# A change to a kernel

A Trainium2 kernel in raw Bass. Each change is traced through the code before it is run; then its result is given, and at the end why.

## The inputs

From the reference program:

~~~python
D_MODEL = 1024
BATCH = 1
SEQ = 256
DEPTH = 1
HEAD_DIM = 64
N_NSA_HEADS = 8
N_NSA_KV = 2
NSA_REP = N_NSA_HEADS // N_NSA_KV
N_FOX_HEADS = 4
N_SB_HEADS = 4
D_NSA = N_NSA_HEADS * HEAD_DIM
D_FOX = N_FOX_HEADS * HEAD_DIM
D_SB = N_SB_HEADS * HEAD_DIM
D_MIX = D_NSA + D_FOX + D_SB
N_NSA_BRANCH = 3
CMP_LEN = 32
CMP_STRIDE = 16
CMP_HIDDEN = 128
SEL_LEN = 64
SEL_TOPK = 16
WINDOW = 512
Q_BLOCK = 128
N_EXPERTS = 32
TOP_K = 4
D_EXPERT = D_MODEL
SWIGLU_LIMIT = 7.0
SWIGLU_ALPHA = 1.702
MOE_BLOCK = 256
DEEPNORM_ALPHA = (2 * DEPTH) ** 0.25
DEEPNORM_BETA = (8 * DEPTH) ** -0.25
LN_EPS = 1e-5
RMS_EPS = 1e-6
NEG_INF = -1e30
FORGET_BIAS_INIT = 3.0
COL_NSA_Q = D_NSA
COL_NSA_KV = N_NSA_BRANCH * 2 * N_NSA_KV * HEAD_DIM
COL_NSA_GATE = N_NSA_BRANCH * N_NSA_HEADS
COL_FOX_QKV = 3 * D_FOX
COL_FOX_F = N_FOX_HEADS
COL_SB_QKV = 3 * D_SB
OFF_NSA_KV = COL_NSA_Q
OFF_NSA_GATE = OFF_NSA_KV + COL_NSA_KV
OFF_FOX_QKV = OFF_NSA_GATE + COL_NSA_GATE
F32 = jnp.float32
~~~

The reference program's inputs, by name, type and shape:

~~~text
x: float32 [1, 256, 1024]
w_in: float32 [1, 1024, 2844]
b_in: float32 [1, 2844]
cmp_pos_k: float32 [1, 32, 64]
cmp_pos_v: float32 [1, 32, 64]
cmp_w1_k: float32 [1, 2048, 128]
cmp_w2_k: float32 [1, 128, 64]
cmp_w1_v: float32 [1, 2048, 128]
cmp_w2_v: float32 [1, 128, 64]
g_out: float32 [1, 1024]
w_out: float32 [1, 1024, 1024]
ln1_g: float32 [1, 1024]
ln1_b: float32 [1, 1024]
router_w: float32 [1, 1024, 32]
router_b: float32 [1, 32]
w_gate_up: float32 [1, 32, 1024, 2048]
b_gate_up: float32 [1, 32, 2048]
w_down: float32 [1, 32, 1024, 1024]
b_down: float32 [1, 32, 1024]
ln2_g: float32 [1, 1024]
ln2_b: float32 [1, 1024]
~~~

## The kernel

This version passes the check below. Parts that the changes do not touch are left out, as marked.

~~~python
from contextlib import ExitStack
import concourse.bass as bass
from concourse import mybir
ALU = mybir.AluOpType
ACT = mybir.ActivationFunctionType
AX = mybir.AxisListType
F32 = mybir.dt.float32
BF16 = mybir.dt.bfloat16
U32 = mybir.dt.uint32
I32 = mybir.dt.int32
P = 128
TOKENS = 256
TB = TOKENS // P
D = 1024
KT = D // P
DH = 64
CMP_LEN, CMP_STRIDE, CMP_BLOCKS = 32, 16, 16
N_EXPERTS = 32
TOP_K = 4
PAIRS = N_EXPERTS // 2
SLOTS = 64
XSLOTS = 32
MAX_EXTRA = (TOKENS - SLOTS) // XSLOTS
EXPERTS_PADDED = N_EXPERTS + 2
GU_CHUNKS = 4
DN_CHUNKS = 4
ALPHA = 2.0 ** 0.25
SCALE = DH ** -0.5
LN_EPS, RMS_EPS = 1e-5, 1e-6
# ... lines 30 to 40 left out
def hybrid_layer(nc, x, w_in, b_in, pos_k, pos_v, w1_k, w2_k, w1_v, w2_v, g_out, w_out, ln1_g, ln1_b,
                 router_w, router_b, w_gu, b_gu, w_dn, b_dn, ln2_g, ln2_b, out):
    with ExitStack() as ctx:
# ... lines 44 to 47 left out
        GU = KT * 2 * D
        WB = sb("WB", 2 * GU + KT * D)
        reg_b, reg_a, reg_dn = WB[:, 0:GU], WB[:, GU:2 * GU], WB[:, 2 * GU:2 * GU + KT * D]
        gu_slot = [reg_a.rearrange("p (k n) -> p k n", k=KT), reg_b.rearrange("p (k n) -> p k n", k=KT)]
        dn_slot = reg_dn.rearrange("p (k n) -> p k n", k=KT)
# ... lines 53 to 65 left out
        def carver(region):
            at = [0]
            def take(cols, **shape):
                a = region[:, at[0]:at[0] + cols]
                at[0] += cols
                if shape:
                    names = " ".join(shape)
                    a = a.rearrange(f"p ({names}) -> p {names}", **shape)
                return a
            return take
        X = sb("X", TB * D)
        x_sb = X[:, :].rearrange("p (b d) -> p b d", b=TB)
# ... lines 78 to 81 left out
        take = carver(S2[:, :])
# ... lines 83 to 88 left out
        take = carver(S2[:, KT * TOKENS:])
# ... lines 90 to 92 left out
        take = carver(S2[:, :])
        xg = take(KT * 2 * SLOTS, k=KT, s=2 * SLOTS)
# ... lines 95 to 97 left out
        actT = take(512, c=4, s=P)
        ysb = take(1024, n=2, d=512)
        actTx = take(256, c=4, s=2 * XSLOTS)
        act_x = yx = take(512)
        xgx = yx[:, 0:KT * XSLOTS].rearrange("p (k s) -> p k s", k=KT)
        CTx = take(TB * P, b=TB, t=P)
        ohwx = take(TB * P, b=TB, s=P)
        ohx = take(TB * XSLOTS, b=TB, s=XSLOTS)
        ohw = take(TB * P, b=TB, s=P)
        CT = take(TB * P, b=TB, t=P)
# ... lines 108 to 114 stand in the diff
        iota_s = take(SLOTS)
        pidx = take(SLOTS)
        posm = take(EXPERTS_PADDED * TB, e=EXPERTS_PADDED, b=TB)
        wts = take(EXPERTS_PADDED * TB, e=EXPERTS_PADDED, b=TB)
        lg = take(TB * N_EXPERTS, b=TB, e=N_EXPERTS)
# ... lines 120 to 122 left out
        st = take(TB * 12 + 4 * TB)
# ... lines 124 to 132 left out
        before = take(2 * P)
# ... lines 134 to 137 left out
        take = carver(reg_b)
# ... lines 139 to 145 left out
        take = carver(reg_b[:, QUARTER:])
# ... lines 147 to 156 left out
        take = carver(reg_b[:, QUARTER:QUARTER + 4096])
# ... lines 158 to 160 left out
        take = carver(reg_b[:, QUARTER + 4096:QUARTER + 4096 + 4 * 288])
# ... lines 162 to 164 left out
        take = carver(reg_b[:, kv2_at:QUARTER])
# ... lines 166 to 169 left out
        take = carver(S2[:, 5888:])
# ... lines 171 to 177 left out
        take = carver(reg_a[:, 0:GU // 2])
# ... lines 179 to 182 left out
        sp = [take(768) for _ in range(2)]
# ... lines 184 to 186 left out
        take = take_b
# ... lines 188 to 191 left out
        mx = [take(4) for _ in range(3)]
        nmx = [take(4) for _ in range(3)]
        sm = [take(4) for _ in range(3)]
        rr = [take(4) for _ in range(3)]
# ... lines 196 to 201 left out
        csm = take(16)
        ones1 = take(1)
        PB = [ctx.enter_context(nc.psum_tensor(f"PB{i}", [P, 512], F32)) for i in range(8)]
        names = """x_in smalls rows_ld rows_ps bv_ld w1ld wo_ld ln_ld ln2_ld bdn_ld bgu_ld cst zer xt_ps xt_sb proj
# ... lines 206 to 214 stand in the diff
        s_dnl = [[sem(f"s_dnl{e}{c}") for c in range(DN_CHUNKS)] for e in range(2)]
        block = ctx.enter_context(nc.Block())
        feat = [("kc", C_KC, 0), ("vc", C_VC, 0), ("ks", C_KS, 1), ("kw", C_KW, 1),
                ("q0", 0, 2), ("q1", 1, 2), ("q2", 2, 2), ("q3", 3, 2),
# ... lines 219 to 254 left out
            def link(ins):
                n[0] += 1
                ins.then_inc(s[name], 1)
                eng.wait_ge(s[name], n[0])
            return link
        @block.sync
        def _(sp_):
            sp = sp_
            sp.dma_start(x_sb, x[0].rearrange("(b p) d -> p b d", p=P)).then_inc(s["x_in"], 16)
# ... lines 264 to 284 left out
            dn_v = w_dn[0].rearrange("e (k p) n -> e p k n", p=P)
            def load_gu(i, par, c):
                kk = KT // GU_CHUNKS
                src = gu_v[2 * i + par] if isinstance(i, int) else gu_v[bass.ds(2 * i + par, 1)].rearrange("e p k n -> (e p) k n")
                sp.dma_start(gu_slot[par][:, kk * c:kk * c + kk, :], src[:, kk * c:kk * c + kk, :]).then_inc(s_gul[par][c], 16)
            def load_dn(i, par, c):
                kk = KT // DN_CHUNKS
                src = dn_v[2 * i + par] if isinstance(i, int) else dn_v[bass.ds(2 * i + par, 1)].rearrange("e p k n -> (e p) k n")
                sp.dma_start(dn_slot[:, kk * c:kk * c + kk, :], src[:, kk * c:kk * c + kk, :]).then_inc(s_dnl[par][c], 16)
# ... lines 294 to 296 left out
            def use_by_extra_blocks(c):
                return sp.snap(sp.snap(xcount, min_val=0, max_val=96) * 4 + (c + 1), min_val=1, max_val=4 * 97)
# ... lines 299 to 310 left out
            for t, src in ((lng, ln1_g), (lnb, ln1_b)):
                sp.dma_start(t, src[0:1, :].broadcast_to([P, D])).then_inc(s["ln_ld"], 16)
# ... lines 313 to 326 left out
            for c in range(DN_CHUNKS):
                load_dn(0, 0, c)
            sp.wait_ge(s["nx_ok"], 1)
            with sp.Fori(0, PAIRS - 1) as i:
                for par in range(2):
                    count_extra_blocks(2 * i + par)
                    for c in range(GU_CHUNKS):
                        xc = use_by_extra_blocks(c)
                        sp.wait_ge(s["guc"], i * (2 * GU_CHUNKS) + (par * GU_CHUNKS + c + 1))
                        sp.wait_ge(s["xguc"], xc)
                        load_gu(i + 1, par, c)
                    for c in range(DN_CHUNKS):
                        xc = use_by_extra_blocks(c)
                        sp.wait_ge(s["dn_used"], i * (2 * DN_CHUNKS) + (par * DN_CHUNKS + c + 1))
# ... lines 341 to 359 stand in the diff
            sel_op = pool.affine_select
            link(pool.memset(ident, 0.0))
            sel_op(out=ident, in_=ident, compare_op=ALU.not_equal, fill=1.0, base=0, pattern=[[-1, P]],
                   channel_multiplier=1).then_inc(s["cst"], 1)
# ... lines 364 to 383 left out
            pool.tensor_scalar(pidx[32:64, :], pidx[32:64, :], -32.0, None, ALU.add).then_inc(s["tables"], 1)
# ... lines 385 to 412 left out
            pool.tensor_scalar(y, x_sb, ALPHA, None, ALU.mult).then_inc(s["xa"], 1)
            for j in range(2):
# ... lines 415 to 417 left out
                pool.tensor_tensor(zm[j], zc[j], strict_add, ALU.add).then_inc(s["zmk"], 1)
# ... lines 419 to 422 left out
            def reciprocal_deviation(n):
                pool.wait_ge(s["lnstat"], n + 1)
                o = 24 + 4 * (n % 2)
# ... lines 426 to 433 stand in the diff
        def _(act):
            link = chain(act, "a_self")
            for dst, src in ((w2sb[:, 0:DH], w2_k[0]), (w2sb[:, DH:2 * DH], w2_v[0]),
                             (rb, router_b[0:1, :].broadcast_to([P, N_EXPERTS]))):
                act.dma_start(dst, src).then_inc(s["smalls"], 16)
            for b in (1, 3):
                act.wait_ge(s["xt_ps"], b + 1)
                act.activation(xT[:, 2 * b:2 * b + 2, :].rearrange("p k t -> p (k t)"), PB[b][:, :], ACT.Copy)\
# ... lines 442 to 479 left out
            def pta(u):
# ... lines 481 to 483 left out
                act.activation(PT[u % 2][:, 0:384], PB[4][:, 0:384], ACT.Copy).then_inc(s["pta"], 1)
            def squares(i):
# ... lines 486 to 494 left out
                act.activation(oT[:, i, :], ps, ACT.Copy, scale=cols[:, G_OUT_COL + i:G_OUT_COL + i + 1]).then_inc(s["oscaled"], 1)
            for t in range(NSA + 3):
                if t < NSA:
                    exps(t)
                if t == 1:
                    act.wait_ge(s["pct"], 1)
                    act.activation(PcT, PB[5][:, 0:256], ACT.Copy).then_inc(s["pct_sb"], 1)
# ... lines 502 to 532 left out
            act.dma_start(bgu[32:32 + N_EXPERTS, 0:D], b_gu[0][:, D:2 * D]).then_inc(s["bgu_ld"], 16)
            for b in range(TB):
                for h in range(2):
                    act.wait_ge(s["x1t"], 2 * b + h + 1)
                    act.activation(x1T[:, 4 * h:4 * h + 4, P * b:P * b + P],
                                   PB[x1t_bank(b, h)][:, :].rearrange("p (k t) -> p k t", k=4), ACT.Copy)\
# ... lines 539 to 546 stand in the diff
            def slots_to_sbuf(h, bank, n):
                act.wait_ge(s["ga"], n)
                act.activation(xg[:, 4 * h:4 * h + 4, :].rearrange("p k s -> p (k s)"), PB[bank][:, :], ACT.Copy)\
                   .then_inc(s["xg_ok"], 1)
# ... lines 551 to 554 left out
            def extra_slots():
                act.reg_add(xcount, xcount, 1)
                xc = act.snap(xcount, min_val=1, max_val=96)
                act.wait_ge(s["xga"], xc)
                act.activation(yx[:, 0:KT * XSLOTS], PB[4][:, 0:KT * XSLOTS], ACT.Copy).then_inc(s["xxg"], 1)
# ... lines 560 to 562 left out
            def extra_act_copy():
                xc = act.snap(xcount, min_val=1, max_val=96)
                act.wait_ge(s["xct"], xc)
                act.activation(CTx[:, :, :].rearrange("p b t -> p (b t)"), PB[7][:, 0:256], ACT.Copy)\
                   .then_inc(s["xctd"], 1)
                act.wait_ge(s["xat"], xc)
                act.activation(actTx[:, :, :].rearrange("p c s -> p (c s)"), PB[6][:, 0:256], ACT.Copy)\
                   .then_inc(s["xactT"], 1)
            def extra_outputs():
                act.wait_ge(s["xdnc"], act.snap(act.snap(xcount, min_val=0, max_val=96) * 4 + DN_CHUNKS, min_val=1, max_val=4 * 97))
                act.activation(yx, PB[6][:, :], ACT.Copy).then_inc(s["xyd"], 1)
            def sigmoid(n):
                act.wait_ge(s["g_ok"], n)
                act.activation(act_sb, gt, ACT.Sigmoid, scale=SWIGLU_ALPHA).then_inc(s["sig"], 1)
            def act_columns(bank, n):
                act.wait_ge(s["at"], n)
                act.activation(actT[:, :, :].rearrange("p c s -> p (c s)"), PB[bank][:, :], ACT.Copy)\
# ... lines 580 to 586 stand in the diff
                act.wait_ge(s["dn_used"], n * DN_CHUNKS)
                act.activation(ysb[64 * e:64 * e + 64, 1, :], PB[7][64:128, :], ACT.Copy).then_inc(s["ysb_ok"], 1)
            def extra_blocks(t):
                n = act.value_load(nx[0:1, t:t + 1] if isinstance(t, int) else nx[0:1, bass.ds(t, 1)], min_val=0,
                                   max_val=MAX_EXTRA)
                with act.If(n > 0):
                    with act.Fori(0, n):
                        extra_slots()
                        extra_sigmoid()
                        extra_act_copy()
# ... lines 597 to 606 stand in the diff
            extra_blocks(0)
            with act.Fori(0, PAIRS - 1) as i:
                sigmoid(2 * i + 2)
                slots_to_sbuf(0, 6, 2 * i + 3)
                slots_to_sbuf(1, 4, 2 * i + 4)
                expert_output(0, 2 * i + 1)
                act_columns(6, 2 * i + 2)
                extra_blocks(2 * i + 1)
                sigmoid(2 * i + 3)
                expert_output(1, 2 * i + 2)
# ... lines 617 to 627 stand in the diff
            def mm(o, l, r, start, stop):
                return mm_(o, l, r, start=start, stop=stop, skip_group_check=True)
            pe.wait_ge(s["x_in"], 16)
            pe.wait_ge(s["cst"], 1)
            for b4 in range(4):
                for k in (2 * b4, 2 * b4 + 1):
                    for b in range(TB):
                        ins = tr(PB[b4][:, (k % 2) * 256 + P * b:(k % 2) * 256 + P * b + P],
                                 x_sb[:, b, P * k:P * k + P], ident)
                ins.then_inc(s["xt_ps"], 1)
            pe.wait_ge(s["rows_ld"], 16 * 8)
            tr(PB[7][:, 0:N_ROWS], rows[0:N_ROWS, :], ident[0:N_ROWS, 0:N_ROWS]).then_inc(s["rows_ps"], 1)
            pe.wait_ge(s["xt_sb"], 4)
            def project(n):
# ... lines 642 to 650 left out
                for k in range(KT):
# ... lines 652 to 660 left out
                    else:
                        c, w_, _, _ = toks[base]
# ... lines 663 to 678 left out
            tr(PB[5][:, 0:64], hx[0:64, :], ident[0:64, 0:64]).then_inc(s["hidt"], 1)
# ... lines 680 to 704 left out
            def transposes(u):
                pe.wait_ge(s["scaled"], u + 1)
                l = L[u % 3]
                for h in range(2):
# ... lines 709 to 716 left out
                    tr(PB[4 + h][:, 256:384], l[:, 384 + 256 * h:512 + 256 * h], ident).then_inc(s["pts"], 1)
# ... lines 718 to 793 left out
            def out_project(n):
                g, b, h = op_order[n]
                bank = PB[op_bank[n]]
# ... lines 797 to 842 left out
            pe.wait_ge(s["foldok"], 1)
            for b in range(TB):
                for h in range(2):
                    pe.wait_ge(s["x1ok"], 2 * b + h + 1)
                    if b == 1 and h == 0:
                        pe.wait_ge(s["ymix"], 12)
                    for k in range(4):
                        ins = tr(PB[x1t_bank(b, h)][:, P * k:P * k + P],
# ... lines 851 to 856 stand in the diff
                for k in range(KT):
                    if k % 4 == 0:
                        pe.wait_ge(s["x1tsb"], 2 * b + k // 4 + 1)
                    q = 32 * (k % 4)
                    ins = mm(PB[b][q:q + 32, 0:P], rw[:, k, :], x1T[:, k, P * b:P * b + P], k < 4, k >= 4)
                ins.then_inc(s["lgp"], 1)
                pe.wait_ge(s["lgc"], b + 1)
                mm(PB[b][:, 256:256 + N_EXPERTS], lgT[:, b, :], fold, True, True).then_inc(s["lgt"], 1)
            pe.wait_ge(s["route"], 1)
# ... lines 866 to 868 left out
            pe.wait_ge(s["route"], 2)
            mm(PB[2][:, 32:64], before[:, 0:P], msk[:, 1, :], False, False)
            mm(PB[2][:, 64:96], before[:, P:256], msk[:, 1, :], False, True).then_inc(s["cntp"], 1)
            acc = lambda b, h: PB[2 * b + h]
            def gather(h, bank):
# ... lines 874 to 877 left out
                ins.then_inc(s["ga"], 1)
            def combine():
                for b in range(TB):
                    for h in range(2):
                        ins = mm(acc(b, h)[:, :], CT[:, b, :], ysb[:, h, :], False, False)
                ins.then_inc(s["comb"], 1)
            def gate_up_chunk(c, e):
                for k in range(2 * c, 2 * c + 2):
                    for n in range(4):
                        ins = mm(PB[4 + n // 2][64 * (n % 2):64 * (n % 2) + 64, :], xg[:, k, 64 * e:64 * e + 64],
                                 gu_slot[e][:, k, 512 * n:512 * n + 512], k == 0, False)
                return ins
# ... lines 890 to 895 left out
            def gate_up_bias(e):
                for n in range(4):
                    r = 32 * (n // 2)
                    ins = mm(PB[4 + n // 2][64 * (n % 2):64 * (n % 2) + 64, :], sel[r:r + 32, e, :],
                             bgu[r:r + 32, 512 * (n % 2):512 * (n % 2) + 512], False, True)
                return ins
# ... lines 902 to 906 left out
            def gate_up(e, loaded, n):
                for c in range(GU_CHUNKS):
                    pe.wait_ge(s_gul[e][c], 16 * loaded)
                    gate_up_chunk(c, e).then_inc(s["guc"], 1)
                pe.wait_ge(s["oht"], n)
                gate_up_bias(e).then_inc(s["gu"], 1)
# ... lines 913 to 925 left out
            def down(e, loaded, n, first=False):
                pe.wait_ge(s["actT"], n)
                if not first:
                    pe.wait_ge(s["ysb_ok"], n)
                    pe.wait_ge(s["ysb_dv"], n - 1)
                for c in range(DN_CHUNKS):
                    pe.wait_ge(s_dnl[e][c], 16 * loaded)
                    down_chunk(c).then_inc(s["dn_used"], 1)
# ... lines 934 to 938 left out
            def weight_transposes():
                for b in range(TB):
                    ins = tr(PB[6][:, P * b:P * b + P], ohw[:, b, :], ident)
                ins.then_inc(s["ct"], 1)
            pe.wait_ge(s["ohs"], 1)
            gather(0, 6)
            gather(1, 7)
            def clear_outputs():
                pe.wait_ge(s["ctxz"], 1)
                pe.wait_ge(s["nx_ok"], 1)
                zeros = CTx[:, 0, :].bitcast(BF16)
                for b in range(TB):
# ... lines 951 to 961 stand in the diff
                pe.reg_add(xcount, xcount, 1)
                xc = pe.snap(xcount, min_val=1, max_val=96)
                pe.wait_ge(s["xoh"], xc)
                for k in range(KT):
                    for b in range(TB):
                        ins = mm(PB[4][:, XSLOTS * k:XSLOTS * k + XSLOTS], x_sb[:, b, P * k:P * k + P], ohx[:, b, :],
                                 k == 0 and b == 0, b == TB - 1)
                ins.then_inc(s["xga"], 1)
                pe.wait_ge(s["xxg"], xc)
            def extra_act_transposes():
                xc = pe.snap(xcount, min_val=1, max_val=96)
                pe.wait_ge(s["xact"], pe.snap(xc + 1, min_val=2, max_val=97))
                for b in range(TB):
                    ins = tr(PB[7][:, P * b:P * b + P], ohwx[:, b, :], ident)
                ins.then_inc(s["xct"], 1)
                for c in range(4):
                    ins = tr(PB[6][:, 64 * c:64 * c + 64], act_x[0:64, P * c:P * c + P], ident[0:64, 0:64])
                ins.then_inc(s["xat"], 1)
            def extra_combine():
                xc = pe.snap(xcount, min_val=1, max_val=96)
                pe.wait_ge(s["xyd"], xc)
# ... lines 983 to 989 stand in the diff
                    with pe.Fori(0, count):
                        extra_gather()
                        pe.wait_ge(s[pb6_copied], copies)
                        for c in range(GU_CHUNKS):
                            extra_gate_up_chunk(c, e).then_inc(s["xguc"], 1)
                        extra_gate_up_bias(e).then_inc(s["xgu"], 1)
                        pe.wait_ge(s["ysb_ok"], outputs_copied + 1)
                        if not (isinstance(outputs_copied, int) and outputs_copied == 0):
                            pe.wait_ge(s["ysb_dv"], outputs_copied)
                        extra_act_transposes()
                        xc = pe.snap(xcount, min_val=1, max_val=96)
                        pe.wait_ge(s["xctd"], xc)
# ... lines 1002 to 1020 stand in the diff
                gate_up(1, i + 1, 2 * i + 2)
                pe.wait_ge(s["ohs"], i + 2)
                pe.wait_ge(s["ct_sb"], i + 1)
# ... lines 1024 to 1026 left out
                down(0, i + 1, 2 * i + 1)
                pe.wait_ge(s["xg_ok"], 2 * i + 4)
                act_transposes(6, 2 * i + 2)
                extra_blocks(1, i + 1, 2 * i + 1, "actT", 2 * i + 2, 2 * i + 1)
                gate_up(0, i + 2, 2 * i + 3)
                down(1, i + 1, 2 * i + 2)
                act_transposes(5, 2 * i + 3)
                weight_transposes()
                pe.wait_ge(s["ysb_ok"], 2 * i + 3)
# ... lines 1036 to 1051 stand in the diff
            ts, tt, stt, cp = dve.tensor_scalar, dve.tensor_tensor, dve.scalar_tensor_tensor, dve.tensor_copy
            dve.wait_ge(s["tables"], 3)
            dve.wait_ge(s["cst"], 1)
            link(tt(fold, ident[:, 0:32], ident[:, 32:64], ALU.add))
            link(tt(fold, fold, ident[:, 64:96], ALU.add))
            tt(fold, fold, ident[:, 96:128], ALU.add).then_inc(s["foldok"], 1)
            for r in range(4):
                for g in range(2):
                    stt(alibi[:, 2 * r + g, :], dist, slope(4 * g + r), causal, ALU.mult, ALU.add)
            for b in (0, 2):
                dve.wait_ge(s["xt_ps"], b + 1)
                cp(xT[:, 2 * b:2 * b + 2, :].rearrange("p k t -> p (k t)"), PB[b][:, :]).then_inc(s["xt_sb"], 1)
            dve.wait_ge(s["rows_ps"], 1)
            cp(cols, PB[7][:, 0:N_ROWS]).then_inc(s["kvp_ok"], 1)
# ... lines 1066 to 1068 left out
            def evict(n):
# ... lines 1070 to 1076 left out
                if base in toks:
                    c, w, at, _ = toks[base]
# ... lines 1079 to 1100 left out
            ts(gs, V[:, :, V_GATE:V_GATE + 24], -80.0, None, ALU.max).then_inc(s["g_in"], 1)
# ... lines 1102 to 1105 left out
            tt(hu[0:64, :], h2[0:64, :], hx[0:64, :], ALU.mult).then_inc(s["hid_dve"], 1)
            dve.wait_ge(s["hid_act"], 1)
            stt(hx[0:64, :], hu[0:64, :], 1.0, hx[0:64, :], ALU.add, ALU.mult).then_inc(s["hid_dve"], 1)
# ... lines 1109 to 1128 left out
            tt(VCZ, PB[7][:, 0:DH].unsqueeze(1).broadcast_to([P, 8, DH]),
               vmask.unsqueeze(2).broadcast_to([P, 8, DH]), ALU.mult).then_inc(s["kcv_sb"], 1)
# ... lines 1131 to 1135 left out
            tt(Lc3, Lc3, cmx.unsqueeze(2).broadcast_to([P, 16, 16]), ALU.subtract).then_inc(s["cexp_in"], 1)
            evict(11)
            def compressed_probabilities():
# ... lines 1139 to 1146 left out
                tt(Lc3, Lc3, csm.unsqueeze(2).broadcast_to([P, 16, 16]), ALU.mult).then_inc(s["pc"], 1)
            def ttr(u):
# ... lines 1149 to 1161 left out
                ts(nmx[u % 3], m, -1.0, None, ALU.mult).then_inc(s["ttr"], 1)
# ... lines 1163 to 1175 left out
            def ptb(u):
# ... lines 1177 to 1179 left out
                cp(PT[u % 2][:, 384:768], PB[5][:, 0:384]).then_inc(s["ptb"], 1)
            def add_square(i):
                kind, r = o_order[i]
                if r > 0:
                    dve.wait_ge(s["oscaled"], i + 1)
                    a = ssq[:, {"nsa": 0, "fox": 1, "sb": 2}[kind], :]
                    tt(a, a, sq, ALU.add).then_inc(s["ssq_acc"], 1)
                    dve.wait_ge(s["ssq_acc"], sum(1 for _, q in o_order[:i + 1] if q > 0))
            for t in range(NSA + 3):
# ... lines 1189 to 1200 left out
                if t == 7:
# ... lines 1202 to 1204 left out
                    for b in range(TB):
                        cp(lfb[:, b, :, :], lf[:, b, :].unsqueeze(2).broadcast_to([P, 4, P])).then_inc(s["logf"], 1)
                if t == NSA + 1:
                    dve.wait_ge(s["clq"], 1)
                    cp(ncq.rearrange("p b h -> p (b h)"), PB[3][:, 0:8]).then_inc(s["clq_sb"], 1)
# ... lines 1210 to 1218 left out
            def copy_sb_scores(j):
                dve.wait_ge(s["zs"], j + 1)
                cp(zc[j][:, 512:768], PB[0][:, 0:256])
                cp(zc[j][:, 0:512], PB[1][:, :]).then_inc(s["zcp"], 1)
            def softplus(j):
# ... lines 1224 to 1226 left out
                tt(sp[j], sp[j], strict_01, ALU.mult).then_inc(s["spm"], 1)
            def sb_exponent(j):
                dve.wait_ge(s["incl"], j + 1)
                tt(zm[j][:, 512:768], zm[j][:, 512:768], PB[2 * j][:, 0:256], ALU.add)
                tt(zm[j][:, 0:512], zm[j][:, 0:512], PB[2 * j + 1][:, :], ALU.add).then_inc(s["arg"], 1)
# ... lines 1232 to 1245 left out
            def mean_square(g):
                dve.wait_ge(s["ssqm"], 2 * g + 2)
                ts(rms[:, 2 * g:2 * g + 2], PB[0][:, 2 * g:2 * g + 2], 1.0 / (512, 256, 256)[g], RMS_EPS, ALU.mult,
                   ALU.add).then_inc(s["rms_in"], 1)
# ... lines 1250 to 1259 left out
            dve.wait_ge(s["xa"], 1)
# ... lines 1261 to 1270 left out
            def half_stats(v, b, h):
                return dve.bn_stats(st[:, 12 * b + 6 * h:12 * b + 6 * h + 6], v[:, b, 512 * h:512 * h + 512])
            def norm(v, b, n, g, bt, dst, loaded):
                o = 24 + 4 * b
                link(dve.bn_aggr(st[:, o:o + 2], st[:, 12 * b:12 * b + 12]))
                ts(st[:, o + 1:o + 2], st[:, o + 1:o + 2], LN_EPS, None, ALU.add).then_inc(s["lnstat"], 1)
                dve.wait_ge(s[loaded], 48 if loaded == "ln_ld" else 32)
                for h in range(2):
                    c = slice(512 * h, 512 * h + 512)
                    ins = stt(v[:, b, c], v[:, b, c], st[:, o:o + 1], g[:, c], ALU.subtract, ALU.mult)
                link(ins)
                dve.wait_ge(s["lnp"], n)
                for h in range(2):
                    c = slice(512 * h, 512 * h + 512)
                    yield stt(dst[:, b, c], v[:, b, c], st[:, o + 2:o + 3], bt[:, c], ALU.mult, ALU.add)
            for b in range(TB):
# ... lines 1287 to 1293 left out
                for ins in norm(y, b, b + 1, lng, lnb, x_sb, "ln_ld"):
                    ins.then_inc(s["x1ok"], 1)
            def route(b):
# ... lines 1297 to 1303 left out
                dve.tensor_reduce(msk[:, b, :], oh4[:, b, :, :], AX.X, ALU.add).then_inc(s["route"], 1)
                ts(lg[:, b, :], lg[:, b, :], m8[:, b, 0:1], None, ALU.subtract).then_inc(s["ract"], 1)
            dve.wait_ge(s["x1ok"], 2 * TB)
            route(0)
            dve.memset(CTx, 0.0).then_inc(s["ctxz"], 1)
# ... lines 1309 to 1313 left out
            dve.wait_ge(s["cntp"], 1)
            dve.wait_ge(s["route"], 2)
            pm = posm[:, 0:N_EXPERTS, :].rearrange("p e b -> p b e")
            link(stt(pm, PB[2][:, 0:2 * N_EXPERTS].rearrange("p (b e) -> p b e", b=TB), -NOT_ROUTED, msk, ALU.add, ALU.mult))
            ts(pm, pm, NOT_ROUTED, None, ALU.add).then_inc(s["routed"], 1)
            dve.wait_ge(s["routed"], 1)
            tt(oh.rearrange("p b (e s) -> p b e s", e=2), iota_s.unsqueeze(1).unsqueeze(1).broadcast_to([P, TB, 2, SLOTS]),
               posm[:, 0:2, :].rearrange("p e b -> p b e").unsqueeze(3).broadcast_to([P, TB, 2, SLOTS]), ALU.is_equal)\
                .then_inc(s["ohs"], 1)
# ... lines 1323 to 1325 left out
            for j in range(1, MAX_EXTRA):
                dst = nx[:, 0:N_EXPERTS] if j == MAX_EXTRA - 1 else n_sum[j % 2]
                ins = stt(dst, count, float(SLOTS + XSLOTS * j), n_sum[(j - 1) % 2], ALU.is_gt, ALU.add)
                if j < MAX_EXTRA - 1:
                    link(ins)
            ins.then_inc(s["nx_ok"], 1)
            for b in range(TB):
                dve.wait_ge(s["rsum"], b + 1)
                link(dve.tensor_tensor_reduce(lg[:, b, :], lg[:, b, :], msk[:, b, :], 1.0, 0.0, ALU.mult, ALU.add,
                                              row1[:, b:b + 1]))
                link(dve.reciprocal(row1[:, b:b + 1], row1[:, b:b + 1]))
                link(ts(lg[:, b, :], lg[:, b, :], row1[:, b:b + 1], None, ALU.mult))
                ins = cp(wts[:, 0:N_EXPERTS, b], lg[:, b, :])
# ... lines 1339 to 1345 stand in the diff
                for e in range(2):
                    for b in range(TB):
                        pc, wc = curp[:, 2 * e + b:2 * e + b + 1], curw[:, 2 * e + b:2 * e + b + 1]
                        ts(oh[:, b, 64 * e:64 * e + 64], iota_s, pc, None, ALU.is_equal)
                        ins = ts(ohw[:, b, 64 * e:64 * e + 64], iota_s, pc, wc, ALU.is_equal, ALU.mult)
                ins.then_inc(s["ohs"], 1)
            def expert_rows(e):
                ts(sel[:, e, :], pidx, ecnt[:, e:e + 1], None, ALU.is_equal).then_inc(s["oht"], 1)
            def next_expert_rows(e, n):
                ts(ecnt[:, e:e + 1], ecnt[:, e:e + 1], 2.0, None, ALU.add).then_inc(s["cse"], 1)
                dve.wait_ge(s["cse"], n)
# ... lines 1357 to 1361 left out
            ins.then_inc(s["xact"], 1)
            expert_rows(0)
            expert_rows(1)
            def activations(gate, up, rows, a, g_ok, clip, upg, sig, done, count):
                g, u, a = gt[0:rows, :], ut[0:rows, :], a[0:rows, :]
                ts(g, gate, LIMIT, None, ALU.min).then_inc(s[g_ok], 1)
                ts(u, up, LIMIT, -LIMIT, ALU.min, ALU.max).then_inc(s[clip], 1)
                dve.wait_ge(s[clip], count)
                stt(u, u, 1.0, g, ALU.add, ALU.mult).then_inc(s[upg], 1)
                dve.wait_ge(s[upg], count)
                dve.wait_ge(s[sig], count)
                tt(a, u, a, ALU.mult).then_inc(s[done], 1)
# ... lines 1374 to 1377 left out
            def extra_one_hots():
                dve.reg_add(xcount, xcount, 1)
                xc = dve.snap(xcount, min_val=1, max_val=96)
                earlier = dve.snap(xc * 4, min_val=4, max_val=4 * 96)
                dve.wait_ge(s["xin"], dve.snap(xexperts, min_val=1, max_val=N_EXPERTS))
                dve.wait_ge(s["xdnc"], earlier)
                ts(curx, curx, -float(XSLOTS), None, ALU.add).then_inc(s["xcur"], 1)
                dve.wait_ge(s["xcur"], xc)
# ... lines 1386 to 1391 left out
            def extra_activations(E1):
                xc = dve.snap(xcount, min_val=1, max_val=96)
                dve.wait_ge(s["act"], E1)
                dve.wait_ge(s["xact"], xc)
                dve.wait_ge(s["xgu"], xc)
                activations(PB[6][0:64, :], PB[6][64:128, :], 2 * XSLOTS, act_x, "xgok", "xclip", "xupg", "xsig", "xact", xc)
            def expert_activations(n):
                dve.wait_ge(s["gu"], n)
                activations(PB[4][:, :], PB[5][:, :], P, act_sb, "g_ok", "clip", "upg", "sig", "act", n)
            def expert_output(e, n):
                dve.wait_ge(s["dn_used"], n * DN_CHUNKS)
                cp(ysb[64 * e:64 * e + 64, 0, :], PB[7][0:64, :]).then_inc(s["ysb_dv"], 1)
            def extra_blocks(t, activations_done):
                at = (lambda a: a[:, t:t + 1, :]) if isinstance(t, int) else (lambda a: a[:, bass.ds(t, 1), :])
                n = dve.value_load(nx[0:1, t:t + 1] if isinstance(t, int) else nx[0:1, bass.ds(t, 1)], min_val=0,
                                   max_val=MAX_EXTRA)
                with dve.If(n > 0):
                    ts(curx, at(posm).rearrange("p e b -> p (e b)"), -float(SLOTS - XSLOTS), None, ALU.add)
                    cp(xw, at(wts).rearrange("p e b -> p (e b)")).then_inc(s["xin"], 1)
                    dve.reg_add(xexperts, xexperts, 1)
                    with dve.Fori(0, n):
                        extra_one_hots()
                        extra_activations(activations_done)
                dve.nop()
            def next_one_hots(i):
                cp(curp, posm[:, 2:4, :].rearrange("p e b -> p (e b)") if isinstance(i, int) else
                   posm[:, bass.ds(2 * i + 2, 2), :].rearrange("p e b -> p (e b)"))
                cp(curw, wts[:, 2:4, :].rearrange("p e b -> p (e b)") if isinstance(i, int) else
                   wts[:, bass.ds(2 * i + 2, 2), :].rearrange("p e b -> p (e b)")).then_inc(s["cur"], 1)
                dve.wait_ge(s["cur"], i + 1)
                dve.wait_ge(s["ct"], i + 1)
                dve.wait_ge(s["ga"], 2 * i + 2)
                one_hots(1)
            expert_activations(1)
            extra_blocks(0, 1)
            next_one_hots(0)
            with dve.Fori(0, PAIRS - 1) as i:
                expert_activations(2 * i + 2)
                next_expert_rows(0, 2 * i + 1)
                expert_output(0, 2 * i + 1)
                extra_blocks(2 * i + 1, 2 * i + 2)
                expert_activations(2 * i + 3)
                next_expert_rows(1, 2 * i + 2)
# ... lines 1435 to 1455 stand in the diff
_OUTS = [((1, 256, 1024), 'float32')]
def kernel(**inputs):
    import numpy as _np
    import concourse.bacc as _bacc
# ... lines 1460 to 1467 left out
    for i, (shape, dtype) in enumerate(_OUTS):
# ... lines 1469 to 1473 left out
~~~

## The check

Each version is built for the chip and then run in the instruction-level simulator with its race detector on. The run must end, and the outputs must be finite and agree with the reference within bounds. A version can fail by a data race, a semaphore race, a deadlock, NaN or inf, wrong values, a read of memory that it has not written, or a refusal by the build. The simulator fills memory that was never written with NaN and refuses most reads of bytes that still belong to an earlier tile.

## Change 1, to the kernel above

~~~diff
--- before.py
+++ after.py
@@ -108,7 +108,14 @@
         oh = take(TB * P, b=TB, s=P)
         sel = take(2 * SLOTS, e=2, s=SLOTS)
         yf = S2[:, 0:TB * D].rearrange("p (b d) -> p b d", b=TB)
-        fg, fb = reg_a[:, 0:D], reg_a[:, D:2 * D]
+        take = carver(reg_a)
+        fg, fb = take(D), take(D)
+        b_rows = take(512)
+        y_last = [take(512) for _ in range(3)]
+        CT_last = take(4 * P, e=2, b=TB, t=P)
+        ohw_last = take(4 * P, e=2, b=TB, s=P)
+        x_scale = take(P)
+        w_rows = take(P)
         K = sb("K", 1202)
         take = carver(K[:, :])
         ident = take(P)
@@ -206,9 +213,9 @@
         ev_dve ev_act kvp_ok g_in g_exp hid hid_dve hid_act hidt hidt_sb kcv kcv_sb csc cexp_in cexp pc pct
         pct_sb logf lf_act clq clq_sb fb_ps fb_ok tables masks sc ttr exp scaled pts pta ptb pv oscaled
         ssq_acc zs zcp sps zmk spm incl arg aexp ssqm rms_in rms_p op ymix lnstat lnp x1ok x1t x1tsb lgt
-        route ract rsum cntp routed xin ysb_ok ysb_dv clip upg cur cse xclip xupg xcur wt_ps xa ohs oht ga
+        route ract rsum cntp routed xin ysb_ok ysb_dv clip upg cur cse xclip xupg xcur xa ohs oht ga
         xg_ok guc g_ok sig act at actT dn_used ct ct_sb comb xoh xga xxg xct xctd xgu gu xguc xdnc xgok xsig
-        xact xat xactT xyd fout outd v_self a_self p_self lgp lgc foldok nx_ok wts_ok ctxz ysbz ctz""".split()
+        xact xat xactT xyd fout outd v_self a_self p_self lgp lgc foldok nx_ok wts_ok ctxz """.split()
         s = {n: sem("s_" + n) for n in names}
         s_win = [sem(f"s_win{i}") for i in range(len(W_IN_GROUPS))]
         s_gul = [[sem(f"s_gul{e}{c}") for c in range(GU_CHUNKS)] for e in range(2)]
@@ -341,19 +348,26 @@
                         sp.wait_ge(s["xdnc"], xc)
                         load_dn(i + par, 1 - par, c)
             count_extra_blocks(N_EXPERTS - 2)
-            for c in range(DN_CHUNKS):
-                xc = use_by_extra_blocks(c)
-                sp.wait_ge(s["dn_used"], (N_EXPERTS - 2) * DN_CHUNKS + c + 1)
-                sp.wait_ge(s["xdnc"], xc)
-                load_dn(PAIRS - 1, 1, c)
+            kk = KT // DN_CHUNKS
+            for h in range(2):
+                for c in range(DN_CHUNKS):
+                    if h == 0:
+                        xc = use_by_extra_blocks(c)
+                        sp.wait_ge(s["dn_used"], (N_EXPERTS - 2) * DN_CHUNKS + c + 1)
+                        sp.wait_ge(s["xdnc"], xc)
+                    sp.dma_start(dn_slot[:, kk * c:kk * c + kk, 512 * h:512 * h + 512],
+                                 dn_v[N_EXPERTS - 1, :, kk * c:kk * c + kk, 512 * h:512 * h + 512])\
+                      .then_inc(s_dnl[1 - h][c], 16)
             sp.wait_ge(s["guc"], (N_EXPERTS - 1) * GU_CHUNKS)
             sp.wait_ge(s["xguc"], use_by_extra_blocks(GU_CHUNKS - 1))
             for t, src in ((fg, ln2_g), (fb, ln2_b)):
                 sp.dma_start(t, src[0:1, :].broadcast_to([P, D])).then_inc(s["ln2_ld"], 16)
             for b in range(TB):
-                sp.wait_ge(s["fout"], b + 1)
-                sp.dma_start(out[0, P * b:P * b + P, :], yf[:, b, :]).then_inc(s["outd"], 16)
-            sp.wait_ge(s["outd"], 16 * TB)
+                for h in range(2):
+                    sp.wait_ge(s["fout"], 2 * b + h + 1)
+                    sp.dma_start(out[0, P * b:P * b + P, 512 * h:512 * h + 512], yf[:, b, 512 * h:512 * h + 512])\
+                      .then_inc(s["outd"], 16)
+            sp.wait_ge(s["outd"], 16 * 2 * TB)
         @block.gpsimd
         def _(pool):
             link = chain(pool, "p_self")
@@ -426,8 +440,6 @@
                 pool.tensor_tensor(st[:, o + 2:o + 3], st[:, o + 1:o + 2], half[:, 0:1], ALU.pow).then_inc(s["lnp"], 1)
             for b in range(TB):
                 reciprocal_deviation(b)
-            pool.wait_ge(s["x1ok"], 2 * TB)
-            pool.memset(ysb, 0.0).then_inc(s["ysbz"], 1)
             for b in range(TB):
                 reciprocal_deviation(TB + b)
         @block.scalar
@@ -539,8 +551,6 @@
                        .then_inc(s["x1tsb"], 1)
                 act.wait_ge(s["lgp"], b + 1)
                 act.activation(lgT[:, b, :], PB[b][:, 0:P], ACT.Copy).then_inc(s["lgc"], 1)
-            act.wait_ge(s["ysbz"], 1)
-            act.dma_start(ysb[0:N_EXPERTS, :, :], b_dn[0].rearrange("e (h d) -> e h d", h=2)).then_inc(s["bdn_ld"], 16)
             for b in range(TB):
                 act.wait_ge(s["ract"], b + 1)
                 act.activation(lg[:, b, :], lg[:, b, :], ACT.Exp).then_inc(s["rsum"], 1)
@@ -580,7 +590,8 @@
                    .then_inc(s["actT"], 1)
             def combine_weights(n):
                 act.wait_ge(s["ct"], n)
-                act.wait_ge(s["comb"], n)
+                if not (isinstance(n, int) and n == 1):
+                    act.wait_ge(s["comb"], n - 1)
                 act.activation(CT[:, :, :].rearrange("p b t -> p (b t)"), PB[6][:, 0:256], ACT.Copy)\
                    .then_inc(s["ct_sb"], 1)
             def expert_output(e, n):
@@ -597,10 +608,6 @@
                         extra_outputs()
                 act.nop()
             sigmoid(1)
-            act.wait_ge(s["wt_ps"], 1)
-            act.wait_ge(s["ctz"], 1)
-            act.activation(CT[0:N_EXPERTS, :, :].rearrange("p b t -> p (b t)"), PB[7][0:N_EXPERTS, 0:256],
-                           ACT.Copy).then_inc(s["ysb_ok"], 1)
             act_columns(5, 1)
             combine_weights(1)
             act.wait_ge(s["nx_ok"], 1)
@@ -617,11 +624,23 @@
                 act_columns(5, 2 * i + 3)
                 combine_weights(i + 2)
                 extra_blocks(2 * i + 2)
+            act.wait_ge(s["guc"], (N_EXPERTS - 1) * GU_CHUNKS)
+            for j in range(4):
+                act.dma_start(b_rows[32 * j:32 * j + 32, :], b_dn[0][:, 512 * (j % 2):512 * (j % 2) + 512])\
+                   .then_inc(s["bdn_ld"], 16)
+            act.wait_ge(s["ct"], PAIRS + 1)
+            act.activation(w_rows, PB[7][:, 0:P], ACT.Copy).then_inc(s["ct_sb"], 1)
+            act.activation(CT_last[:, :, :, :].rearrange("p e b t -> p (e b t)"), PB[6][:, :], ACT.Copy)\
+               .then_inc(s["ct_sb"], 1)
+            def last_output(n, bank, used):
+                act.wait_ge(s["dn_used"], used)
+                act.activation(y_last[n][64:128, :], PB[bank][64:128, :], ACT.Copy).then_inc(s["ysb_ok"], 1)
             sigmoid(N_EXPERTS)
-            expert_output(0, N_EXPERTS - 1)
+            last_output(0, 7, (N_EXPERTS - 1) * DN_CHUNKS)
             act_columns(6, N_EXPERTS)
             extra_blocks(N_EXPERTS - 1)
-            expert_output(1, N_EXPERTS)
+            last_output(1, 5, N_EXPERTS * DN_CHUNKS)
+            last_output(2, 7, (N_EXPERTS + 1) * DN_CHUNKS)
         @block.tensor
         def _(pe):
             mm_, tr = pe.matmul, pe.transpose
@@ -851,6 +870,8 @@
                                  x_sb[:, b, P * (4 * h + k):P * (4 * h + k) + P], ident)
                         if k < 2:
                             ins.then_inc(s[("xguc", "xdnc")[k]], 1)
+                        if b == h == 0 and k == 2:
+                            ins.then_inc(s["ysb_ok"], 1)
                     ins.then_inc(s["x1t"], 1)
                 if b == 0:
                     pe.wait_ge(s["ymix"], 11)
@@ -951,11 +972,6 @@
                     for h in range(2):
                         for q in range(2):
                             mm(acc(b, h)[:, 256 * q:256 * q + 256], zeros[:, 0:P], zeros[:, 0:256], q == 0, False)
-            def expert_weight_transposes():
-                pe.wait_ge(s["wts_ok"], 1)
-                for b in range(TB):
-                    ins = tr(PB[7][0:N_EXPERTS, P * b:P * b + P], lg[:, b, :], ident)
-                ins.then_inc(s["wt_ps"], 1)
             xcount = pe.alloc_register("pe_extra_blocks")
             pe.reg_mov(xcount, 0)
             def extra_gather():
@@ -983,7 +999,7 @@
                 for b in range(TB):
                     for h in range(2):
                         mm(acc(b, h)[:, :], CTx[64 * h:64 * h + 64, b, :], yx[64 * h:64 * h + 64, :], False, False)
-            def extra_blocks(e, loaded, t, pb6_copied, copies, outputs_copied):
+            def extra_blocks(e, loaded, t, pb6_copied, copies, outputs_copied, halves=False):
                 count = pe.value_load(nx[0:1, t:t + 1] if isinstance(t, int) else nx[0:1, bass.ds(t, 1)], min_val=0,
                                       max_val=MAX_EXTRA)
                 with pe.If(count > 0):
@@ -1002,19 +1018,17 @@
                         pe.wait_ge(s["xactT"], xc)
                         for c in range(DN_CHUNKS):
                             pe.wait_ge(s_dnl[e][c], 16 * loaded)
+                            if halves:
+                                pe.wait_ge(s_dnl[1 - e][c], 16 * (loaded + 1))
                             extra_down_chunk(c).then_inc(s["xdnc"], 1)
                         extra_combine()
                 pe.nop()
             pe.wait_ge(s["xg_ok"], 2)
             pe.wait_ge(s["bgu_ld"], 32)
             gate_up(0, 1, 1)
-            expert_weight_transposes()
             clear_outputs()
             act_transposes(5, 1)
             weight_transposes()
-            pe.wait_ge(s["ysb_ok"], 1)
-            pe.wait_ge(s["bdn_ld"], 16)
-            combine()
             extra_blocks(0, 1, 0, "ct_sb", 1, 0)
             with pe.Fori(0, PAIRS - 1) as i:
                 pe.wait_ge(s["actT"], 2 * i + 1)
@@ -1036,16 +1050,62 @@
                 pe.wait_ge(s["ysb_dv"], 2 * i + 2)
                 combine()
                 extra_blocks(0, i + 2, 2 * i + 2, "ct_sb", i + 2, 2 * i + 2)
+            def last_weight_transposes():
+                pe.wait_ge(s["ohs"], PAIRS + 2)
+                pe.wait_ge(s["ct_sb"], PAIRS)
+                for e in range(2):
+                    for b in range(TB):
+                        tr(PB[6][:, 256 * e + P * b:256 * e + P * b + P], ohw_last[:, e, b, :], ident)
+                for j in range(4):
+                    ins = mm(PB[7][32 * j:32 * j + 32, 0:P], lg[:, j // 2, :], ident, True, True)
+                ins.then_inc(s["ct"], 1)
+            def residual():
+                for b in range(TB):
+                    for h in range(2):
+                        mm(acc(b, h)[:, :], x_scale, x_sb[:, b, 512 * h:512 * h + 512], False, False)
+            def down_biases():
+                pe.wait_ge(s["bdn_ld"], 64)
+                pe.wait_ge(s["ct_sb"], PAIRS + 1)
+                for j in range(4):
+                    mm(acc(j // 2, j % 2)[:, :], w_rows[32 * j:32 * j + 32, :], b_rows[32 * j:32 * j + 32, :], False, False)
+            def last_down_chunk(h, bank, c):
+                pe.wait_ge(s_dnl[1 - h][c], 16 * (PAIRS + h))
+                for k in range(2 * c, 2 * c + 2):
+                    r = 64 * (k % 2)
+                    ins = mm(PB[bank][r:r + 64, :], actT[:, k % 4, 64 * (k // 4):64 * (k // 4) + 64],
+                             dn_slot[:, k, 512 * h:512 * h + 512], k < 2, k >= KT - 2)
+                ins.then_inc(s["dn_used"], 1)
+            def last_combine(h):
+                pe.wait_ge(s["ysb_ok"], N_EXPERTS + 1 + h)
+                pe.wait_ge(s["ysb_dv"], N_EXPERTS + h)
+                for b in range(TB):
+                    mm(acc(b, h)[:, :], CT_last[:, 1, b, :], y_last[1 + h], False, h == 1).then_inc(s["comb"], 1)
             pe.wait_ge(s["actT"], N_EXPERTS - 1)
-            gate_up(1, PAIRS, N_EXPERTS)
-            pe.wait_ge(s["ct_sb"], PAIRS)
+            beside = (last_weight_transposes, residual, down_biases)
+            for c in range(GU_CHUNKS):
+                pe.wait_ge(s_gul[1][c], 16 * PAIRS)
+                gate_up_chunk(c, 1).then_inc(s["guc"], 1)
+                if c < len(beside):
+                    beside[c]()
+            pe.wait_ge(s["oht"], N_EXPERTS)
+            gate_up_bias(1).then_inc(s["gu"], 1)
             down(0, PAIRS, N_EXPERTS - 1)
+            pe.wait_ge(s["ct_sb"], PAIRS + 2)
             act_transposes(6, N_EXPERTS)
-            extra_blocks(1, PAIRS, N_EXPERTS - 1, "actT", N_EXPERTS, N_EXPERTS - 1)
-            down(1, PAIRS, N_EXPERTS)
-            pe.wait_ge(s["ysb_ok"], N_EXPERTS + 1)
-            pe.wait_ge(s["ysb_dv"], N_EXPERTS)
-            combine()
+            extra_blocks(1, PAIRS, N_EXPERTS - 1, "actT", N_EXPERTS, N_EXPERTS - 1, halves=True)
+            pe.wait_ge(s["ysb_ok"], N_EXPERTS)
+            pe.wait_ge(s["ysb_dv"], N_EXPERTS - 1)
+            for b in range(TB):
+                for h in range(2):
+                    mm(acc(b, h)[:, :], CT_last[64 * h:64 * h + 64, 0, b, :], y_last[0][64 * h:64 * h + 64, :], False, False)
+            pe.wait_ge(s["actT"], N_EXPERTS)
+            for c in range(DN_CHUNKS):
+                last_down_chunk(0, 5, c)
+            for c in range(DN_CHUNKS - 1):
+                last_down_chunk(1, 7, c)
+            last_combine(0)
+            last_down_chunk(1, 7, DN_CHUNKS - 1)
+            last_combine(1)
         @block.vector
         def _(dve):
             link = chain(dve, "v_self")
@@ -1339,7 +1399,6 @@
                 if b == 0:
                     link(ins)
             ins.then_inc(s["wts_ok"], 1)
-            dve.memset(CT, 0.0).then_inc(s["ctz"], 1)
             dve.wait_ge(s["wts_ok"], 1)
             def one_hots(step):
                 ins = None
@@ -1435,21 +1494,42 @@
                 expert_output(1, 2 * i + 2)
                 extra_blocks(2 * i + 2, 2 * i + 3)
                 next_one_hots(i + 1)
+            for e in range(2):
+                for b in range(TB):
+                    for j in range(2):
+                        t = N_EXPERTS - 2 + e
+                        ts(ohw_last[:, e, b, 64 * j:64 * j + 64], iota_s, posm[:, t, b:b + 1], wts[:, t, b:b + 1],
+                           ALU.is_equal, ALU.mult)
+            ts(x_scale, ident, ALPHA, None, ALU.mult).then_inc(s["ohs"], 1)
+            def last_output(n, bank, used):
+                dve.wait_ge(s["dn_used"], used)
+                cp(y_last[n][0:64, :], PB[bank][0:64, :]).then_inc(s["ysb_dv"], 1)
             expert_activations(N_EXPERTS)
-            expert_output(0, N_EXPERTS - 1)
+            last_output(0, 7, (N_EXPERTS - 1) * DN_CHUNKS)
             extra_blocks(N_EXPERTS - 1, N_EXPERTS)
-            expert_output(1, N_EXPERTS)
-            dve.wait_ge(s["comb"], PAIRS + 1)
+            last_output(1, 5, N_EXPERTS * DN_CHUNKS)
+            def last_stats(b, h):
+                dve.wait_ge(s["comb"], PAIRS + 2 * h + b)
+                return dve.bn_stats(st[:, 12 * b + 6 * h:12 * b + 6 * h + 6], PB[2 * b + h][:, :])
             for b in range(TB):
+                last_stats(b, 0)
+            last_output(2, 7, (N_EXPERTS + 1) * DN_CHUNKS)
+            for b in range(TB):
+                o = 24 + 4 * b
+                link(last_stats(b, 1))
+                link(dve.bn_aggr(st[:, o:o + 2], st[:, 12 * b:12 * b + 12]))
+                ts(st[:, o + 1:o + 2], st[:, o + 1:o + 2], LN_EPS, None, ALU.add).then_inc(s["lnstat"], 1)
+            dve.wait_ge(s["ln2_ld"], 32)
+            for b in range(TB):
+                o = 24 + 4 * b
                 for h in range(2):
-                    ins = stt(yf[:, b, 512 * h:512 * h + 512], x_sb[:, b, 512 * h:512 * h + 512], ALPHA,
-                              PB[2 * b + h][:, :], ALU.mult, ALU.add)
+                    c = slice(512 * h, 512 * h + 512)
+                    ins = stt(yf[:, b, c], PB[2 * b + h][:, :], st[:, o:o + 1], fg[:, c], ALU.subtract, ALU.mult)
                 link(ins)
-                half_stats(yf, b, 0)
-                link(half_stats(yf, b, 1))
-                for h, ins in enumerate(norm(yf, b, TB + b + 1, fg, fb, yf, "ln2_ld")):
-                    if h == 1:
-                        ins.then_inc(s["fout"], 1)
+                dve.wait_ge(s["lnp"], TB + b + 1)
+                for h in range(2):
+                    c = slice(512 * h, 512 * h + 512)
+                    stt(yf[:, b, c], yf[:, b, c], st[:, o + 2:o + 3], fb[:, c], ALU.mult, ALU.add).then_inc(s["fout"], 1)
     return nc
 _INS = ['x', 'w_in', 'b_in', 'cmp_pos_k', 'cmp_pos_v', 'cmp_w1_k', 'cmp_w2_k', 'cmp_w1_v', 'cmp_w2_v', 'g_out', 'w_out',
         'ln1_g', 'ln1_b', 'router_w', 'router_b', 'w_gate_up', 'b_gate_up', 'w_down', 'b_down', 'ln2_g', 'ln2_b']
~~~

### Trace

1. Hunks in order.
- Views: `fg, fb` now come from a carver over `reg_a`, with `b_rows`, `y_last`, `CT_last`, `ohw_last`, `x_scale`, `w_rows`.
- Names: `wt_ps`, `ysbz`, `ctz` go.
- Sync: expert 31's down weights load in column halves on `s_dnl[1]` and `s_dnl[0]`; output leaves in four DMAs.
- Pool: the `ysb` memset and its `x1ok` wait go.
- Scalar: early `b_dn` load and `CT` bias copy go; `combine_weights` waits `comb` n-1; a tail with bias DMAs, `w_rows`, `CT_last`, `last_output`.
- Tensor: `ysb_ok` +1 at one x1 transpose; weight transposes and first `combine()` go; tail rewritten with `residual`, `down_biases`, `last_down_chunk` (PB5, PB7), `last_combine`.
- Vector: `CT` memset goes; tail builds `ohw_last`, `x_scale`, takes statistics from PB0..PB3, normalises from PSUM.

2. Space. The carve is 2048 + 512 + 1536 + 512 + 512 + 128 + 128 = 5376 columns; `reg_a` has GU = 8*2*1024 = 16384. No allocation grows. `CT_last` has e*b*t = 2*2*128 = 512, matching `take(4 * P, ...)`.

3. When is `reg_a` free? It is `gu_slot[0]`, last holding expert 30. `guc` is 4 from the first `gate_up`, plus 8 in each of 15 trips: 124 = (N_EXPERTS - 1)*4. Scalar waits 124 before the `b_rows` DMAs. Could expert 30's extra blocks still read the slot? Scalar has left `extra_blocks(2 * i + 2)` at i=14, whose `extra_outputs` waits `xdnc` past each block's gate matmuls. Vector has waited `gu` 31 and, per extra block, `xgu`. Sync waits `guc` 124 and `xguc`. All three writers are ordered after the reads.

4. `ysb_ok`. The removed scalar +1 is replaced by the transpose at b=h=0, k=2, once; k=3 carries `x1t`, so no instruction has two. Trip i gives 2i+2 and 2i+3; after i=14 it is 31. `last_output` gives 32, 33, 34. Waits: `down(0, PAIRS, 31)` needs 31; expert 30's combine 32; `last_combine(h)` 33 and 34. `ysb_dv` is 30, then 31, 32, 33, against waits 31, 32, 33. Can tensor and scalar increments meet one wait in either order? Scalar's first follows `dn_used` 4, which follows the transpose on the tensor queue. Closed.

5. `comb`. 15 after the loop. `combine_weights(i + 2)` waits i+1, which is trip i's own `combine()`, the last reader of the old CT. At i=0: CT(1) is read, `comb` 1, then overwritten. In trip i the tensor queue issues `weight_transposes()` and `combine()` before any wait on `ct_sb` i+2, so no cycle. The tail gives 16, 17 (h=0, b=0,1), then 18, 19; `PAIRS + 2 * h + b` asks exactly 16, 17, 18, 19.

6. Removed clears. Was `ysb` or `CT` relied on as zero? The first loop `combine()` waits `ysb_ok` 3 and `ysb_dv` 2, when both row halves and both column halves of `ysb` are written. `CT` is written whole by `combine_weights(1)`. The removed `wts_ok` wait preceded `clear_outputs`, but that still waits `nx_ok`; the printed vector code between `nx_ok` and `wts_ok` touches only `lg`, `msk`, `row1`, `wts`. First `ohw`: `gate_up` waits `oht` 1, incremented by `expert_rows(0)`, which follows the `xact` increment on the vector queue. The early use is covered.

7. `ohs`, `ct`, `ct_sb`. `ohs` is 1, plus `next_one_hots(0..15)` = 17, plus `x_scale` = 18 = PAIRS+2. `ct` is 1 + 15 = 16; the tail makes 17 = PAIRS+1. `ct_sb` is 16, then 17 (`w_rows`), 18 (`CT_last`). PB6 is overwritten after `ct_sb` 16; PB7 after `ysb_ok` 31 and `ysb_dv` 30 had been awaited in trip 14, and extra transposes there end with `xctd`. `down(0)` rewrites PB7 after the 17 wait in `down_biases`; `act_transposes(6, ...)` rewrites PB6 after 18.

8. Down weights. `s_dnl[0]` reaches 256 with expert 30, `s_dnl[1]` 240 with expert 29. Half 0 makes `s_dnl[1]` 256, half 1 makes `s_dnl[0]` 272; `16 * (PAIRS + h)` on `s_dnl[1 - h]` matches. The Trainium skill's DMA page warns that two DMAs in flight on one semaphore can satisfy a wait early. Here half 1 is issued after `dn_used` 124, hence after the tensor engine's waits for 256 on `s_dnl[0]`. The same wait orders the write after the old reads, and `xdnc` covers extra blocks. `halves=True` waits both halves for expert 31's extra blocks.

9. Arithmetic. `ohw_last` repeats 64 slots twice, so `CT_last` rows 0:64 and 64:128 are equal. Expert 30: rows 64h hold column half h, combined with K=64. Expert 31: even k in rows 0:64, odd k in 64:128, both for half h; the K=128 combine sums the partials. Starts at k=0 and k=1 are in different quadrants. `actT[:, k % 4, 64 * (k // 4)...]` fits rows 0:64 as the first 512 columns. `w_rows[32j]` is block j//2's weights, `b_rows[32j]` column half j%2, target `acc(j // 2, j % 2)`: consistent. `x_scale` gives ALPHA*x. All accumulate on banks cleared by `clear_outputs`.

10. Row tiles: the skill's PSUM page makes different row tiles of one tiling mode into one bank × quadrant a collision. `down_biases` takes rows 0, 32, 64, 96 into PB0, PB1, PB2, PB3; expert 30's combine takes row 0 into PB0/PB2 and row 64 into PB1/PB3. Within each of the two, different row tiles target different banks. Start partitions are multiples of 32.

11. PB5 and PB7. `last_down_chunk(0, 5, ...)` follows `actT` 32, hence the vector reads of PB5. `dn_used` is 128 after it, 132 after half 1, matching `N_EXPERTS * 4` and 33*4. Vector takes partitions 0:64 and scalar 64:128, so the concurrent copies use different quadrants. While PB0 is read for statistics (`comb` 16), the tensor engine writes PB2 then PB7; nothing writes PB0 again.

12. Cycle check. The tensor queue's last `last_combine(1)` needs vector's `last_output(2)`, which follows statistics needing `comb` 17, issued earlier by `last_combine(0)`; that needs only `last_output(1)`. Scalar's wait for `ct` 17 precedes `sigmoid(32)`; `ct` 17 needs vector's `ohs` 18, placed before `expert_activations(32)`. No cycle.

13. Final norm. `link(last_stats(b, 1))` is awaited before `bn_aggr`, also linked; `lnstat` becomes 3, 4 as pool's `n + 1` asks, and `lnp` 3, 4. `yf` covers S2 columns 0:2048, written after `comb` 19, when the matmuls are finished; scalar's read of `gt` precedes the awaited `sig`. `stt` has one PSUM tensor and one SBUF tensor, with `fg` after `ln2_ld` 32. The second `stt` follows `link(ins)`. `fout` reaches 4, `2 * b + h + 1` is 1..4, `outd` 64.

14. `lg` is now read at the end. Its last printed write is the scaling by `row1`; views at lines 120 to 122 are left out, but they come from the same advancing carver.

15. Nothing failed. The riskiest access is the reuse of `gu_slot[0]` by three engines while expert 31 runs; `gu` 31 / `xgu` on vector, `guc` 124 on scalar and sync close it. The half-split down load is next, closed by `dn_used` 124. The forecast is a pass, with residual doubt in the omitted lines.

Verdict before the run: it passes the check (chance of passing: 86 in 100).

### Result

The version passed the check. It also gave the right result on a Trainium2 chip.

## Why change 1 passed

A near version failed with a data race:

~~~text
PsumBankConflict: PSUM bank conflict (core 0): Activation READ(PB7) and the earlier DVE READ(PB7) both use PSUM bank 7, partitions 0-31, and nothing orders them: the earlier instruction is DVE instruction #754 and engine Activation is only synchronized with DVE instructions through #750.
Prior Instruction I-3451 : DVE TensorCopy wait:S[s_dn_used]>=124 out=[dt.float32@WB_set+18944:[[40960, 128], [1, 256]]] in=[dt.float32@PB7_set:[[512, 128], [1, 256]]]  update:S[s_ysb_dv]++1
[cut]
~~~

From that version to this one (the hunks that bear on the fault; 3 others are left out):

~~~diff
--- before.py
+++ after.py
@@ -358,5 +358,5 @@
                     sp.dma_start(dn_slot[:, kk * c:kk * c + kk, 512 * h:512 * h + 512],
                                  dn_v[N_EXPERTS - 1, :, kk * c:kk * c + kk, 512 * h:512 * h + 512])\
-                      .then_inc(s_dnl[1][c], 16)
+                      .then_inc(s_dnl[1 - h][c], 16)
             sp.wait_ge(s["guc"], (N_EXPERTS - 1) * GU_CHUNKS)
             sp.wait_ge(s["xguc"], use_by_extra_blocks(GU_CHUNKS - 1))
@@ -635,5 +635,5 @@
             def last_output(n, bank, used):
                 act.wait_ge(s["dn_used"], used)
-                act.activation(y_last[n][:, 256:512], PB[bank][:, 256:512], ACT.Copy).then_inc(s["ysb_ok"], 1)
+                act.activation(y_last[n][64:128, :], PB[bank][64:128, :], ACT.Copy).then_inc(s["ysb_ok"], 1)
             sigmoid(N_EXPERTS)
             last_output(0, 7, (N_EXPERTS - 1) * DN_CHUNKS)
@@ -1068,5 +1070,5 @@
                     mm(acc(j // 2, j % 2)[:, :], w_rows[32 * j:32 * j + 32, :], b_rows[32 * j:32 * j + 32, :], False, False)
             def last_down_chunk(h, bank, c):
-                pe.wait_ge(s_dnl[1][c], 16 * (PAIRS + h))
+                pe.wait_ge(s_dnl[1 - h][c], 16 * (PAIRS + h))
                 for k in range(2 * c, 2 * c + 2):
                     r = 64 * (k % 2)
@@ -1502,5 +1504,5 @@
             def last_output(n, bank, used):
                 dve.wait_ge(s["dn_used"], used)
-                cp(y_last[n][:, 0:256], PB[bank][:, 0:256]).then_inc(s["ysb_dv"], 1)
+                cp(y_last[n][0:64, :], PB[bank][0:64, :]).then_inc(s["ysb_dv"], 1)
             expert_activations(N_EXPERTS)
             last_output(0, 7, (N_EXPERTS - 1) * DN_CHUNKS)
~~~

The easiest place to break was the new tail, where Activation and DVE both drain the same PSUM bank after one `dn_used` wait. In `last_output`, Activation reads `PB[bank][64:128, :]` and DVE reads `PB[bank][0:64, :]`, for banks 7, 5 and 7. Nothing orders the two copies, but partitions 0-63 and 64-127 share no 32-partition quadrant.

The near version split by column: `PB[bank][:, 256:512]` against `PB[bank][:, 0:256]`. Both then read all 128 partitions of PB7. The message names this pair: Activation READ(PB7) against the DVE TensorCopy waiting `s_dn_used` >= 124 and incrementing `s_ysb_dv`, partitions 0-31, unordered. The rule is in the message and on the Trainium skill's PSUM page: two engines on one bank and quadrant collide, reads against reads and disjoint columns included; different quadrants do not. On a chip that column split would likely raise the collision error (not run).

The near version also put both column halves of expert 31's down weights on `s_dnl[1][c]`. That let increments of half 1 help meet a wait meant for half 0. Its message does not mention this. Here `s_dnl[1 - h][c]` separates them: half 0 brings `s_dnl[1]` to 256, half 1 brings `s_dnl[0]` to 272.

The trace in hindsight. The forecast was right. Step 11 decided it with "Vector takes partitions 0:64 and scalar 64:128"; step 8 closed the semaphore split. Step 15 ranked `gu_slot[0]` reuse and the down load as riskiest, while the near failure lay at step 11.

Step 11's "nothing writes PB0 again" holds: `residual`, `extra_blocks` and expert 30's combine precede `comb` 16, the later matmuls write PB2, PB7, PB1 and PB3, and DVE's `stt` only reads PB0. `ysb_ok` 31, 32, 33, 34 and `comb` 16 to 19 also recount correctly.

Step 14 rested on left-out lines for `lg`'s place, and step 13 for the `yf` overlap. The pass settles both for the simulator's run.

To carry over. When a change lets Activation and DVE drain one PSUM bank together, check that their partition ranges share no 32-partition quadrant; disjoint columns do not separate them.
